# A change to a kernel

A Trainium2 kernel in raw Bass. Each change is traced through the code before it is run; then its result is given, and at the end why.

## The inputs

From the reference program:

~~~python
D_MODEL = 1024
BATCH = 1
SEQ = 1024
DEPTH = 2
N_MIXERS = 2
N_LAYERS_A = (DEPTH + 1) // 2
N_LAYERS_B = DEPTH // 2
D_FF = 4 * D_MODEL
EPS = 1e-6
CHUNK = 128
A_WIDTH = 2 * D_MODEL
A_GROUPS = 8
A_GROUP_DIM = A_WIDTH // A_GROUPS
B_HEADS = 16
B_HEAD_DIM = D_MODEL // B_HEADS
Q_BLOCK = 128
kernel_name = "hybrid_gmlp_stickbreaking_trunk"
_drawn_inputs = setup_inputs
def setup_inputs(seed: int = 0) -> dict:
    key = jax.random.key(seed)
    ks = jax.random.split(key, 16)
    f32 = jnp.float32
    def nrm(k, shape, scale):
        return jax.random.normal(k, shape, f32) * scale
    x = jax.random.normal(ks[0], (BATCH, SEQ, D_MODEL), f32)
    norm_mix_pre = 1.0 + nrm(ks[1], (DEPTH, D_MODEL), 0.02)
    norm_mix_post = 1.0 + nrm(ks[2], (DEPTH, D_MODEL), 0.02)
    norm_ffn_pre = 1.0 + nrm(ks[3], (DEPTH, D_MODEL), 0.02)
    norm_ffn_post = 1.0 + nrm(ks[4], (DEPTH, D_MODEL), 0.02)
    a_w_in = nrm(ks[5], (N_LAYERS_A, D_MODEL, 2 * A_WIDTH), D_MODEL ** -0.5)
    a_v_g = 1.0 + nrm(ks[6], (N_LAYERS_A, A_WIDTH), 0.02)
    a_v_b = nrm(ks[7], (N_LAYERS_A, A_WIDTH), 0.02)
    a_w_s = nrm(ks[8], (N_LAYERS_A, A_GROUPS, CHUNK, CHUNK), CHUNK ** -0.5)
    a_b_s = 1.0 + nrm(ks[9], (N_LAYERS_A, A_GROUPS, CHUNK), 0.01)
    a_w_out = nrm(ks[10], (N_LAYERS_A, A_WIDTH, D_MODEL), A_WIDTH ** -0.5)
    b_w_qkv = nrm(ks[11], (N_LAYERS_B, D_MODEL, 3 * D_MODEL), D_MODEL ** -0.5)
    b_w_out = nrm(ks[12], (N_LAYERS_B, D_MODEL, D_MODEL), D_MODEL ** -0.5)
    mlp_w1 = nrm(ks[13], (DEPTH, D_MODEL, D_FF), D_MODEL ** -0.5)
    mlp_w2 = nrm(ks[14], (DEPTH, D_FF, D_MODEL), D_FF ** -0.5)
    return {"x": x, "norm_mix_pre": norm_mix_pre, "norm_mix_post": norm_mix_post,
            "norm_ffn_pre": norm_ffn_pre, "norm_ffn_post": norm_ffn_post,
            "a_w_in": a_w_in, "a_v_g": a_v_g, "a_v_b": a_v_b, "a_w_s": a_w_s,
            "a_b_s": a_b_s, "a_w_out": a_w_out, "b_w_qkv": b_w_qkv, "b_w_out": b_w_out,
            "mlp_w1": mlp_w1, "mlp_w2": mlp_w2}
def setup_inputs(seed=0):
    import zlib
    import numpy as np
    out = dict(_drawn_inputs(seed))
    spreads = {}
    factors = {'norm_mix_post': 2.898,
     'norm_ffn_pre': 3.342,
     'norm_ffn_post': 10.38,
     'a_v_g': 33.901,
     'a_v_b': 33.476,
     'a_b_s': 49.698}
    for name, (base, spread) in spreads.items():
        noise = np.random.default_rng([zlib.crc32(name.encode()), seed]).standard_normal(out[name].shape)
        drawn = base * np.exp(spread * noise) if base else spread * noise
        out[name] = __import__('jax').numpy.asarray(drawn.astype(out[name].dtype))
    for name, factor in factors.items():
        out[name] = (out[name] * factor).astype(out[name].dtype)
    return out
~~~

## The kernel

This version passes the check below. Parts that the changes do not touch are left out, as marked.

~~~python
from contextlib import ExitStack
import concourse.bass as bass
import concourse.mybir as mybir
from concourse.alu_op_type import AluOpType as ALU
F32, F32R, BF16 = mybir.dt.float32, mybir.dt.float32r, mybir.dt.bfloat16
ACT = mybir.ActivationFunctionType
P = 128
D = 1024
TOK = 1024
NT = TOK // P
KT = D // P
FF = 4 * D
AW = 2 * D
GROUPS = 8
UC = 256
US = KT * UC
HALF = 512
HEADS, HD = 16, 64
# ... lines 19 to 21 left out
PASSES = ((0, 0), (0, 1), (1, 0))
CH_A, CH_M = AW // UC, FF // UC
U_V = 0
U_A = U_V + AW // UC
U_M0 = U_A + 2 * CH_A
U_V2 = U_M0 + 2 * CH_M
U_QK = U_V2 + D // UC
U_O = U_QK + 2 * D // UC
U_M1 = U_O + D // UC
U_END = U_M1 + 2 * CH_M
FI_V = 0
FI_A = FI_V + NT * AW // UC
FI_M0 = FI_A + 4 * CH_A
FI_V2 = FI_M0 + 4 * CH_M
FI_QK = FI_V2 + NT * D // UC
# ... lines 37 to 42 stand in the diff
BI_M0 = BI_A + 4 * CH_A + 16 * (CH_A - 1)
BI_M1 = BI_M0 + 16 * (CH_M - 1)
AI_A, AI_M0, AI_M1 = 0, 4 * CH_A, 4 * CH_A + 4 * CH_M
def wait(eng, sem, value):
# ... lines 47 to 52 stand in the diff
        with eng.Fori(1, n - 1) as i:
            emit(i)
    if n > 1:
        emit(n - 1)
def mix_item(c):
    return BI_A if isinstance(c, int) and c == 0 else c * 20 + (BI_A - 16)
def s_end(c, bi0, per, extra):
    return bi0 if isinstance(c, int) and c < 0 else c * per + (bi0 + extra + 16)
QP = NT // 2
# ... lines 62 to 70 left out
def build(nc, x, g_mix_pre, g_mix_post, g_ffn_pre, g_ffn_post, w_in, v_g, v_b, w_s, b_s, w_aout,
          w_qkv, w_bout, w1, w2, out):
    ctx = ExitStack()
    with ctx:
        def sem(name):
            return ctx.enter_context(nc.semaphore(name))
        place = [-(-nc.sbuf_base // 64) * 64]
        def at(name, shape, dt, offset=None):
            size = 4 if dt != BF16 else 2
            for s in shape[1:]:
                size *= s
            if offset is None:
                offset = place[0]
                place[0] += -(-size // 32) * 32
                assert place[0] <= 229344, (name, place[0])
            return nc.alloc_sbuf_tensor_at(name, shape, dt, offset=offset)
        hT = [at("hT_hi", [P, KT, TOK], F32R), at("hT_lo", [P, KT, TOK], F32R)]
        o_acc = place[0]
        acc = at("acc", [P, NT, D], F32)
        o_a = place[0]
        a_buf = [[at(f"a{b}_{s}", [P, 2, TOK], F32R) for s in ("hi", "lo")] for b in range(2)]
        stage = at("stage", [P, US], F32)
        wt = [[at(f"w{b}_{s}", [P, US], F32R) for s in ("hi", "lo")] for b in range(2)]
        vring = at("vring", [P, 2, NT, UC], F32, o_acc)
        v2ring = [at(f"v2ring{b}", [P, 4, NT, 2, HD], F32R, o_acc + b * 16384) for b in range(2)]
        q_st = [at(f"q_st{b}", [P, TOK], F32R, o_acc + b * 16384) for b in range(2)]
# ... lines 97 to 103 stand in the diff
        wsT = at("wsT", [P, GROUPS, 2, P], F32R)
        rs_bc = at("rs_bc", [P, GROUPS * P], F32)
        bs_bc = at("bs_bc", [P, GROUPS * P], F32)
        relu = [at(f"relu{b}", [P, HALF], F32, o_const + b * 2048) for b in range(2)]
        o_low = at("o_low", [HD, 2, HALF], F32, o_const)
        o_sum = at("o_sum", [P, 2, HALF], F32, o_const + 4096)
        o_scr = place[0]
        xt = [at(f"xt{b}", [P, D], F32) for b in range(4)]
# ... lines 112 to 115 left out
        vst = at("vst", [P, NT, UC], F32, o_scr)
        vn = [at("vn_hi", [P, NT, UC], F32R, o_scr + 8192), at("vn_lo", [P, NT, UC], F32R, o_scr + 16384)]
        ut = at("ut", [P, 4, HALF], F32, o_scr + 24576)
# ... lines 119 to 125 stand in the diff
        ident_bf = at("ident_bf", [P, P], BF16)
        mask_bf = at("mask_bf", [P, P], BF16)
# ... lines 128 to 131 left out
        stats = at("stats", [P, NT, AW // UC, 6], F32, o_mix)
# ... lines 133 to 140 left out
        psum = ctx.enter_context(nc.psum_tensor("psum", [P, 8, HALF], F32))
        z_ps = [psum[:, 2 * b:2 * b + 2, :].rearrange("p a n -> p (a n)") for b in range(2)]
        xres = [nc.dram_tensor(f"x_res{n}", (TOK, D), F32, kind="Internal").ap() for n in range(3)]
        v_dram = nc.dram_tensor("v_gelu", (AW // UC, P, NT * UC), F32, kind="Internal").ap()
# ... lines 145 to 151 left out
        unit_hi = sem("unit_hi")
        unit_ready = sem("unit_ready")
        front_psum = sem("front_psum")
        act_evac = sem("act_evac")
        dve_evac = sem("dve_evac")
        front_hi = sem("front_hi")
        hT_psum = sem("hT_psum")
# ... lines 159 to 164 stand in the diff
        consts = sem("consts")
        eps_set = sem("eps_set")
# ... lines 167 to 170 left out
        x_in = [sem(f"x_in{b}") for b in range(4)]
        g_in = sem("g_in")
        x_out = sem("x_out")
# ... lines 174 to 179 stand in the diff
        v_stats = sem("v_stats")
        v_out = [sem(f"v_out{b}") for b in range(2)]
        v_norm = sem("v_norm")
        v_sqrt = sem("v_sqrt")
        v_in = sem("v_in")
        vn_nat = sem("vn_nat")
        vn_hi = sem("vn_hi")
        vn_lo = sem("vn_lo")
        bb_set = sem("bb_set")
        gate = sem("gate")
        qk_out = [sem(f"qk_out{b}") for b in range(2)]
# ... lines 191 to 196 left out
        rows_set = sem("rows_set")
# ... lines 198 to 207 left out
        block = ctx.enter_context(nc.Block())
        def cols(w, c):
# ... lines 210 to 215 stand in the diff
        def _(sp):
            def unit(n, src, dst):
                wait(sp, unit_ready, n)
                sp.dma_start(dst, src).then_inc(unit_landed, 16)
            def load_x(b, t):
                if t >= 4:
                    if b < 4:
                        sp.wait_ge(pre, 2 * (NT * b + t - 3))
                    if b:
                        sp.wait_ge(x_out, 16 * (NT * (b - 1) + t - 3))
                elif t == 0:
                    wait(sp, pre, 2 * NT * b)
                    wait(sp, x_out, 16 * NT * (b - 1))
                sp.dma_start(xt[t % 4][:], x_from[b][t]).then_inc(x_in[t % 4], 16)
            def load_g(b):
                wait(sp, pre, 2 * NT * min(b, 4))
                if b:
                    g = (g_mix_post, g_ffn_post)[(b - 1) % 2][(b - 1) // 2:(b - 1) // 2 + 1, :]
                    sp.dma_start(gpost[:], g.to_broadcast([P, D])).then_inc(g_in, 16)
                if b < 4:
                    g = (g_mix_pre, g_ffn_pre)[b % 2][b // 2:b // 2 + 1, :]
                    sp.dma_start(gpre[:], g.to_broadcast([P, D])).then_inc(g_in, 16)
# ... lines 238 to 269 stand in the diff
            unit(U_V, cols(w_in, AW // UC), stage_c)
            for t in range(2, 4):
                load_x(0, t)
            boundary(0)
            unit(U_V + 1, cols(w_in, AW // UC + 1), stage_c)
            sp.dma_start(ws_nat[:], w_s.rearrange("g t s -> t g s")).then_inc(ws_in, 16)
            sp.dma_start(bs_bc[:], b_s.rearrange("(o g) t -> o (g t)", o=1).to_broadcast([P, GROUPS * P])).then_inc(vecs, 16)
            with nc.allow_non_contiguous_dma("two vectors of 2048 values"):
                sp.dma_start(vg_c[:], v_g.rearrange("o (c p) -> p (o c)", p=P)).then_inc(vecs, 16)
# ... lines 279 to 285 stand in the diff
            load_g(1)
            unit(U_M0, cols(w1[0], 0), stage_c)
            boundary(1)
            def mlp_rest(u0, layer):
                def load_up(c):
                    unit(u0 + 2 * c - 1, cols(w1[layer], c), stage_c)
                def step(i):
                    load_up(2 * i + 1)
# ... lines 294 to 310 left out
            def load_qk(h, b):
                wait(sp, z_done, h * NT - NT)
# ... lines 313 to 317 left out
            def load_v(h, b):
                wait(sp, av_done, h * GH - GH)
                sp.dma_start(v_st[b][:].rearrange("p t d -> p (t d)").bitcast(F32),
                             v2_dram[bass.ds(h, 1)].rearrange("o p f -> (o p) f").bitcast(F32)).then_inc(vh_in[b], 16)
# ... lines 322 to 350 left out
        def _(pool):
# ... lines 352 to 363 left out
            def lo(n, b):
                pool.wait_ge(unit_hi, n + 1)
                pool.tensor_tensor(wt[b][1][:], stage[:], wt[b][0][:].bitcast(F32), ALU.subtract).then_inc(unit_ready, 1)
# ... lines 367 to 371 left out
            with pool.Fori(1, (U_O + 2) // 2) as i:
                lo(2 * i, 0)
                lo(2 * i + 1, 1)
            def stick_mult(k, r):
# ... lines 376 to 379 left out
                pool.tensor_tensor(brk[m][e][:, c0:c1], brk[m][e][:, c0:c1], stick[m][e][:, c0 + 1:c1 + 1],
                                   ALU.mult).then_inc(a_done, 1)
# ... lines 382 to 388 stand in the diff
        def _(pe):
            def t_item(evac, fi, bank, ub, f, half):
                wait(pe, evac[0], fi - (3 + evac[1]))
                n = 0
                for k in range(KT):
                    for sw, sh in PASSES:
                        mm = pe.matmul(psum[:, bank, :], wt[ub][sw][:, k * UC + f * P:k * UC + (f + 1) * P],
# ... lines 396 to 399 left out
            def n_item(evac, fi, bank, ub, t, before=3, c0=0):
                if before is not None:
                    wait(pe, evac[0], fi - (before + evac[1]))
                n = 0
                for k in range(KT):
                    for sh, sw in PASSES:
                        mm = pe.matmul(psum[:, bank, c0:c0 + UC], hT[sh][:, k, t * P:(t + 1) * P],
                                       wt[ub][sw][:, k * UC:(k + 1) * UC],
# ... lines 408 to 420 stand in the diff
                for q in range(2):
                    wait(pe, hT_done, HB * b + 2 * t + q - 1)
                    for j in range(4):
                        k = 4 * q + j
                        mm = pe.transpose(psum[:, 2 + q, j * P:(j + 1) * P], h_nat[t % 2][:, k * P:(k + 1) * P], ident[:])
                    mm.then_inc(hT_psum, 1)
            def ready(n):
                pe.wait_ge(unit_ready, n + 1)
            ACT_EV, DVE_EV = (act_evac, 0), (dve_evac, FI_V2)
# ... lines 430 to 433 left out
            for t in range(NT):
                pe.wait_ge(hT_done, 2 * t + 2)
                n_item(ACT_EV, FI_V + t, 4 + t // 2, 0, t, None, (t % 2) * UC).then_inc(front_psum, 1)
# ... lines 437 to 439 left out
            for t in range(NT):
                n_item(ACT_EV, FI_V + NT + t, t % 4, 1, t, None if t < 4 else 3).then_inc(front_psum, 1)
                if t == 3:
                    pe.wait_ge(ws_masked, 1)
                    pe.wait_ge(act_evac, FI_V + NT)
                    for q in range(2):
                        for j in range(4):
                            mm = pe.transpose(psum[:, 4 + q, j * P:(j + 1) * P], ws_nat[:, 4 * q + j, :], ident[:])
                        mm.then_inc(back_psum, 1)
            for q in range(2):
                pe.wait_ge(back_evac, q + 1)
                for s in range(2):
                    mm = pe.matmul(psum[:, 6 + q, :], ones[:], wsT[:, 4 * q:4 * q + 4, s, :],
                                   start=(s == 0), stop=(s == 1))
                mm.then_inc(back_psum, 1)
            def n_units(evac, u0, fi0, i):
                for b in range(2):
                    ready(i * 2 + (u0 + b))
                    for t in range(NT):
                        n_item(evac, i * (2 * NT) + (fi0 + NT * b + t), t % 4, b, t).then_inc(front_psum, 1)
            with pe.Fori(1, AW // UC // 2) as i:
                n_units(ACT_EV, U_V, FI_V, i)
            def chunk_phase(u0, fi0, bi0, ai0, c_n, mix, tail, norm=None, gap=0):
                per = 20 if mix else 16
                def mixing(c, j):
                    half, f = j // 2, j % 2
                    bi = mix_item(c) + j
                    if j == 0:
                        pe.wait_ge(vn_lo, c + 1)
                    pe.wait_ge(back_evac, bi - 1)
                    for t in range(4 * half, 4 * half + 4):
                        bank, c0 = 4 + 2 * (j % 2) + (t % 4) // 2, (t % 2) * 2 * P
                        for sv in range(2):
                            mm = pe.matmul(psum[:, bank, c0:c0 + 2 * P], vn[sv][:, t, f * P:(f + 1) * P],
                                           wsT[:, bass.ds(c, 1)].rearrange("p g s n -> p (g s n)"),
                                           start=(sv == 0), stop=(sv == 1))
                    mm.then_inc(back_psum, 1)
                def up(c, first=False):
                    if first and norm is not None:
                        transposes(norm, NT - 2)
                    ready(u0 + 2 * c - (0 if first else 1))
                    if first and norm is not None:
                        pe.wait_ge(hT_done, HB * norm + NT)
                    for half in range(2):
                        if first and norm is not None and half:
                            pe.wait_ge(hT_done, HB * (norm + 1))
                        for f in range(2):
# ... lines 487 to 493 stand in the diff
                def behind_mix(j):
                    return {0: 1, 1: 2, 2: 2}.get(j, 3) if mix else 3
                def down(c, ab):
# ... lines 497 to 505 stand in the diff
                    up(2 * i + 1)
                    if isinstance(i, int) and i == c_n // 2 - 1:
                        return
                    down(2 * i, 0)
                    up(2 * i + 2)
# ... lines 511 to 534 stand in the diff
            for t in range(NT):
                before = 3 if t >= 4 else 1 if t < 2 else None
                n_item(DVE_EV, FI_V2 + NT + t, t % 4, 1, t, before).then_inc(front_psum, 1)
            with pe.Fori(1, D // UC // 2) as i:
                n_units(DVE_EV, U_V2, FI_V2, i)
            with pe.Fori(0, D // UC) as i:
                for b in range(2):
                    ready(i * 2 + (U_QK + b))
# ... lines 543 to 549 stand in the diff
                    pe.wait_ge(qk_in[hb], (i + k // (2 * NT)) * (6 * 16) + 6 * 16)
                wait(pe, brk_done, i * (2 * NT) + (k - 1))
                s = (tb + 1) * P
                for c0 in range(0, s, HALF):
                    c1 = c0 + max(2 * P, min(HALF, s - c0))
                    for n in range(2):
                        mm = pe.matmul(z_ps[zb][:, c0:c1], q_st[hb][:, tb * P:(tb + 1) * P], k_st[hb][n][:, c0:c1],
                                       start=(n == 0), stop=(n == 1 and c1 < s))
                mm = pe.matmul(z_ps[zb][:, s - P:s], ident_bf[:], mask_bf[:], start=False, stop=True)
                mm.then_inc(z_done, 1)
            def to_keys(i, n, g):
# ... lines 561 to 563 left out
                wait(pe, aT_lo, i * (2 * GH) + (gi - 1))
                for p in (2 * g, 2 * g + 1):
                    for e in range(2):
# ... lines 567 to 570 left out
                        mm = pe.transpose(psum[:, 4 + gi % 2, at_col:at_col + P], brk[m][e][:, col:col + P], ident[:])
                mm.then_inc(aT_psum, 1)
            def values(i, n, g):
# ... lines 574 to 576 left out
                if g == 0 and n % 2 == 0:
                    wait(pe, o_add, i * 4 + (n // 2 - 1))
                pe.wait_ge(aT_lo, i * (2 * GH) + (groups_before(n) + g + 1))
                for p in (2 * g, 2 * g + 1):
                    for s in range(2):
                        mm = pe.matmul(psum[:, 6 + m // 2, (m % 2) * 2 * P:(m % 2 + 1) * 2 * P],
                                       v_st[hb][:, 2 * m + 1 - p, :], aT[n % 2][s][:, p * 2 * P:(p + 1) * 2 * P],
                                       start=(p == 0 and s == 0), stop=(p == 2 * m + 1 and s == 1))
                mm.then_inc(av_done, 1)
            def att_step(i):
                first, last = isinstance(i, int) and i == 0, isinstance(i, int) and i == HEADS // 2 - 1
# ... lines 588 to 594 stand in the diff
                        scores(i, 2 * n + 4)
                    here = pair(n) + 1
                    before = 0 if first and n == 0 else pair(n - 1) + 1
                    for g in range(max(here, before)):
                        if g < here:
                            to_keys(i, n, g)
                        if g < before:
# ... lines 602 to 612 left out
            for u in range(D // UC):
                ready(U_O + u)
                last = u == D // UC - 1
                for t in range(NT):
                    before = 3 if not last or t < 2 else 1
                    n_item(DVE_EV, FI_O + u * NT + t, t % (2 if last else 4), u % 2, t, before).then_inc(front_psum, 1)
                    if last and t >= 2:
                        if t == 2:
                            pe.wait_ge(dve_evac, FI_M1 - NT - FI_V2)
                        transposes(3, t - 2)
            pe.wait_ge(dve_evac, FI_M1 - FI_V2)
            chunk_phase(U_M1, FI_M1, BI_M1, AI_M1, CH_M, False, None, norm=3, gap=ACT_GAP)
        @block.scalar
        def _(act):
            def hi(n, b):
                act.wait_ge(unit_landed, n * 16 + 16)
                act.activation(wt[b][0][:], stage[:], ACT.Copy).then_inc(unit_hi, 1)
            def square_m(b, t):
                n = NT * (b - 1) + t
                if b == 3:
                    act.wait_ge(dve_evac, FI_M1 - FI_V2 - NT + t + 1)
                else:
                    act.wait_ge(back_evac, TAIL[b] + 2 * t + 2)
                wait(act, m_sq, n)
                act.wait_ge(x_sq, NT * b + t if b < 4 else NT * 4)
                act.activation(junk[:], acc[:, t, :], ACT.Square, accum_out=ss[:, 0, t:t + 1]).then_inc(m_sq, 1)
                act.wait_ge(m_sq, n + 1)
                act.activation(rt[:, 0, t:t + 1], ss[:, 0, t:t + 1], ACT.Sqrt, bias=eps[:, 0:1], scale=1.0 / D).then_inc(m_rt, 1)
# ... lines 641 to 647 stand in the diff
                if b:
                    act.wait_ge(m_sq, n - NT + 1)
                act.activation(junk[:], xt[t % 4][:], ACT.Square, accum_out=ss[:, 1, t:t + 1]).then_inc(x_sq, 1)
                act.wait_ge(x_sq, n + 1)
                act.activation(rt[:, 1, t:t + 1], ss[:, 1, t:t + 1], ACT.Sqrt, bias=eps[:, 0:1], scale=1.0 / D).then_inc(x_rt, 1)
            def take_hi(b, t):
                for q in range(2):
                    act.wait_ge(hT_psum, HB * b + 2 * t + q + 1)
                    act.activation(hT[0][:, 4 * q:4 * q + 4, t * P:(t + 1) * P],
                                   psum[:, 2 + q, :].rearrange("p (k n) -> p k n", k=4), ACT.Copy).then_inc(front_hi, 1)
            def boundary(b, u_next=None, freed=None):
                for t in range(NT):
# ... lines 660 to 672 stand in the diff
                    take_hi(b, NT - 1)
                    act.wait_ge(*freed)
                    hi(u_next + 1, 1)
# ... lines 676 to 684 left out
            def v_store(u, b):
                act.dma_start(v_dram[bass.ds(u, 1)].rearrange("o p f -> (o p) f"),
                              vring[:, b].rearrange("p t f -> p (t f)")).then_inc(v_out[b], 16)
            for t in range(NT):
                act.wait_ge(front_psum, FI_V + t + (2 if t % 2 == 0 else 1))
# ... lines 690 to 694 left out
            for t in range(NT):
                act.wait_ge(front_psum, FI_V + NT + t + 1)
                act.activation(vring[:, 1, t, :], psum[:, t % 4, 0:UC], ACT.Gelu).then_inc(act_evac, 1)
                if t == 3:
                    for q in range(2):
                        act.wait_ge(back_psum, q + 1)
# ... lines 701 to 721 left out
            def gate_chunk(c, ab):
                if not (isinstance(c, int) and c == 0):
                    act.wait_ge(back_psum, s_end(c - 2, BI_A, 20, 8))
                    hi(c * 2 + U_A, 0)
                wait(act, vn_nat, c + 1)
                if not (isinstance(c, int) and c == 0):
                    act.wait_ge(back_psum, mix_item(c - 1) + 4)
                act.activation(vn[0][:], vst[:], ACT.Copy).then_inc(vn_hi, 1)
                def gelu(j):
                    act.wait_ge(front_psum, c * 4 + (FI_A + j + 1))
                    wait(act, ch_lo, c * 4 + (j - 3))
                    act.activation(ut[:, j, :], psum[:, j, :], ACT.Gelu).then_inc(act_evac, 1)
                def gated_hi(j):
                    act.wait_ge(back_evac, mix_item(c) + (j + 1))
                    act.wait_ge(back_psum, s_end(c - 2, BI_A, 20, 8))
                    act.activation(a_buf[ab][0][:, j % 2, (j // 2) * HALF:(j // 2 + 1) * HALF], ut[:, j, :],
                                   ACT.Copy).then_inc(ch_hi, 1)
                gelu(0)
                gelu(1)
# ... lines 741 to 749 stand in the diff
                    gate_chunk(0, 0)
                gate_chunk(2 * i + 1, 1)
                if not (isinstance(i, int) and i == CH_A // 2 - 1):
                    gate_chunk(2 * i + 2, 0)
            iterate(act, CH_A // 2, gate_step)
            boundary(1, U_M0, (back_psum, BI_M0))
            def mlp(u0, fi0, ai0, bi0, gap=0):
                def chunk(c, ab):
                    if not (isinstance(c, int) and c == 0):
                        act.wait_ge(back_psum, s_end(c - 2, bi0, 16, 0))
# ... lines 760 to 773 stand in the diff
                    chunk(2 * i + 1, 1)
                    if not (isinstance(i, int) and i == CH_M // 2 - 1):
                        chunk(2 * i + 2, 0)
                iterate(act, CH_M // 2, step)
            mlp(U_M0, FI_M0, AI_M0, BI_M0)
            boundary(2, U_V2, (back_psum, BI_M1))
            for u in range(D // UC):
                b = u % 2
                if u >= 2:
                    act.wait_ge(v2_out[b], 64 * (u // 2))
# ... lines 784 to 790 stand in the diff
                for j in range(4):
                    act.dma_start(v2_dram[4 * u + j].bitcast(F32),
                                  v2ring[b][:, j].rearrange("p t s d -> p (t s d)").bitcast(F32)).then_inc(v2_out[b], 16)
            def qk_step(i):
                for b in range(2):
                    if not (isinstance(i, int) and i == 0):
                        act.wait_ge(qk_out[b], i * 32)
                    for j in range(4):
                        act.wait_ge(front_psum, i * 8 + (FI_QK + 4 * b + j + 1))
                        act.activation(a_buf[b][0][:, j % 2, (j // 2) * HALF:(j // 2 + 1) * HALF], psum[:, j, :],
                                       ACT.Copy).then_inc(front_hi, 1)
                    hi(i * 2 + (U_QK + b + 2), b)
                    act.wait_ge(dve_evac, i * 8 + (FI_QK - FI_V2 + 4 * b + 4))
                    for s in range(2):
                        act.dma_start(qk_dram[s].rearrange("(u p) n -> p u n", p=P)[:, bass.ds(4 * i + 2 * b, 2), :].bitcast(F32),
                                      a_buf[b][s][:].bitcast(F32)).then_inc(qk_out[b], 16)
# ... lines 807 to 814 stand in the diff
                act.wait_ge(z_done, i * (2 * NT) + (k + 1))
                wait(act, a_done, i * (2 * NT) + (k - NT + 1))
                act.activation(stick[m][e][:, (1 - e) * P:(2 * m + 2) * P], z_ps[e][:, 0:(tb + 1) * P],
                               ACT.Sigmoid, scale=-SCALE).then_inc(keep_done, 1)
            def break_tile(i, k):
                _, m, e, tb = tile_of(k)
                wait(act, aT_psum, i * (2 * GH) + groups_before(k // 2 - QP + 1))
                act.activation(brk[m][e][:, (1 - e) * P:(2 * m + 2) * P], z_ps[e][:, 0:(tb + 1) * P],
                               ACT.Sigmoid, scale=SCALE).then_inc(brk_done, 1)
            def keys_hi(i, n, g):
                gi, c0 = groups_before(n) + g, P if g == 0 else 0
                act.wait_ge(aT_psum, i * (2 * GH) + (gi + 1))
                wait(act, av_done, i * (2 * GH) + groups_before(n - 1))
                act.activation(aT[n % 2][0][:, g * HALF + c0:(g + 1) * HALF], psum[:, 4 + gi % 2, c0:HALF],
                               ACT.Copy).then_inc(aT_hi, 1)
            def out_low(i, r):
                act.wait_ge(av_done, i * (2 * GH) + groups_before(2 * r + 2))
                wait(act, o_add, i * 4 + (r - 1))
                act.activation(o_low[:, r % 2, :], psum[HD:P, 6 + r % 2, :], ACT.Copy).then_inc(o_lo, 1)
            def out_hi(i, r):
# ... lines 835 to 837 left out
                act.activation(hT[0][h2 * HD:(h2 + 1) * HD, bass.ds(i, 1), g * HALF:(g + 1) * HALF],
                               o_sum[h2 * HD:(h2 + 1) * HD, g:g + 1, :], ACT.Copy).then_inc(o_hi, 1)
            def att_step(i):
                first, last = isinstance(i, int) and i == 0, isinstance(i, int) and i == HEADS // 2 - 1
                if first:
# ... lines 843 to 848 stand in the diff
                        if not (last and n >= 2 * QP - 2):
                            (keep_tile if g % 2 == 0 else break_tile)(i, 2 * n + 4 + g // 2)
# ... lines 851 to 859 left out
            for u in range(2, D // UC):
                act.wait_ge(front_psum, FI_O + (u - 1) * NT)
                hi(U_O + u, u % 2)
            boundary(3, U_M1, (front_psum, FI_M1))
            mlp(U_M1, FI_M1, AI_M1, BI_M1, ACT_GAP)
            boundary(4)
        @block.vector
# ... lines 867 to 881 stand in the diff
                dve.reciprocal(rstd[:, 1, t:t + 1], rt[:, 1, t:t + 1]).then_inc(pre, 1)
                dve.wait_ge(pre, 2 * n + 1)
                if b == 0 and t == 0:
                    dve.wait_ge(g_in, 16)
                wait(dve, hT_psum, HB * b + 2 * t - 2)
                dve.scalar_tensor_tensor(h_nat[t % 2][:], xt[t % 4][:], rstd[:, 1, t:t + 1], gpre[:], ALU.mult, ALU.mult).then_inc(pre, 1)
# ... lines 888 to 942 left out
            def gate_chunk(c, ab):
# ... lines 944 to 960 left out
                for j in range(4):
                    f = j % 2
                    bi = mix_item(c) + j
# ... lines 964 to 981 left out
            def gate_step(i):
                first = isinstance(i, int) and i == 0
# ... lines 984 to 992 left out
            def finish_tail(b):
                bi, per = TAIL[b], 20 if b == 1 else 16
# ... lines 995 to 1000 left out
            def mlp(ai0, bi0, r0):
                def chunk(c, ab):
                    for j in range(4):
                        dst = (slice(None), j % 2, slice((j // 2) * HALF, (j // 2 + 1) * HALF))
                        dve.wait_ge(ch_hi, c * 4 + (ai0 + j + 1))
                        dve.tensor_tensor(relu[j % 2][:], relu[j % 2][:], relu[j % 2][:], ALU.mult).then_inc(relu_sq, 1)
                        dve.wait_ge(relu_sq, c * 4 + (r0 + j + 1))
                        dve.tensor_tensor(a_buf[ab][1][dst], relu[j % 2][:], a_buf[ab][0][dst].bitcast(F32),
                                          ALU.subtract).then_inc(ch_lo, 1)
                def step(i):
                    first = isinstance(i, int) and i == 0
# ... lines 1012 to 1018 left out
                    s_part(2 * i + 1, bi0, 16, 0, False)
                iterate(dve, CH_M // 2, step)
            mlp(AI_M0, BI_M0, 0)
            boundary(2, finish_tail(2))
            for u in range(D // UC):
                b = u % 2
                for t in range(NT):
# ... lines 1026 to 1032 stand in the diff
                    for j in range(4):
                        dst = (slice(None), j % 2, slice((j // 2) * HALF, (j // 2 + 1) * HALF))
                        dve.wait_ge(front_hi, i * 8 + (hi_count[0] + 4 * b + j + 1))
                        ins = dve.tensor_tensor(a_buf[b][1][dst], psum[:, j, :], a_buf[b][0][dst].bitcast(F32), ALU.subtract)
                        ins.then_inc(dve_evac, 1)
            hi_count[0] += 4 * 2 * D // UC
            dve.wait_ge(x_out, 16 * NT * 2)
# ... lines 1040 to 1051 stand in the diff
                row = stick[m][e][:, (1 - e) * P:(2 * m + 2) * P][:, ::-1]
                dve.tensor_tensor_scan(row, row, row, 1.0, ALU.mult, ALU.bypass).then_inc(stick_done, 1)
            def keys_lo(i, n, g):
# ... lines 1055 to 1057 left out
                dve.tensor_tensor(aT[n % 2][1][dst], psum[:, 4 + gi % 2, c0:HALF],
                                  aT[n % 2][0][dst].bitcast(F32), ALU.subtract).then_inc(aT_lo, 1)
            def out_sum(i, r):
# ... lines 1061 to 1063 left out
                wait(dve, o_split, i * 4 + (r - 1))
                dve.tensor_tensor(o_sum[half, g, :], psum[0:HD, 6 + g, :], o_low[:, g, :], ALU.add).then_inc(o_add, 1)
            def out_lo(i, r):
# ... lines 1067 to 1069 left out
                dst = (half, bass.ds(i, 1), slice(g * HALF, (g + 1) * HALF))
                dve.tensor_tensor(hT[1][dst], o_sum[half, g:g + 1, :], hT[0][dst].bitcast(F32),
                                  ALU.subtract).then_inc(o_split, 1)
            def att_step(i):
                first, last = isinstance(i, int) and i == 0, isinstance(i, int) and i == HEADS // 2 - 1
# ... lines 1075 to 1080 stand in the diff
                    for g in range(4):
                        if more and g % 2 == 0:
# ... lines 1083 to 1092 left out
            def o_part(u, t):
                bank = t % (4 if u < D // UC - 1 else 2)
                dve.wait_ge(front_psum, FI_O + u * NT + t + 1)
# ... lines 1096 to 1106 left out
TAIL = {1: BI_A + 20 * (CH_A - 2) + 8, 2: BI_M0 + 16 * (CH_M - 2), 4: BI_M1 + 16 * (CH_M - 2)}
# ... lines 1108 to 1125 left out
~~~

## The check

Each version is built for the chip and then run in the instruction-level simulator with its race detector on. The run must end, and the outputs must be finite and agree with the reference within bounds. A version can fail by a data race, a semaphore race, a deadlock, NaN or inf, wrong values, a read of memory that it has not written, or a refusal by the build. The simulator fills memory that was never written with NaN and refuses most reads of bytes that still belong to an earlier tile.

## Change 1, to the kernel above

~~~diff
--- before.py
+++ after.py
@@ -37,6 +37,7 @@
 FI_O = FI_QK + 4 * 2 * D // UC
 FI_M1 = FI_O + NT * D // UC
 ACT_GAP = FI_M1 - FI_V2
+V2_FIRST = (0, 1, 4, 5, 6, 7, 0, 1)
 HB = 2 * NT
 BI_SET = 0
 BI_A = BI_SET + 4
@@ -47,6 +48,8 @@
     if isinstance(value, int) and value <= 0:
         return
     eng.wait_ge(sem, value)
+def post_steps(b, t):
+    return 3 * NT * (b - 1) - (NT if b > 3 else 0) + (2 if b == 3 else 3) * (t + 1)
 def iterate(eng, n, emit):
     emit(0)
     if n > 2:
@@ -97,7 +100,8 @@
         k_st = [[at(f"k_st{b}{s}", [P, TOK], F32R, o_acc + b * 16384 + 4096 * (s + 1)) for s in range(2)]
                 for b in range(2)]
         v_st = [at(f"v_st{b}", [P, NT, 2 * HD], F32R, o_acc + b * 16384 + 12288) for b in range(2)]
-        brk = [[at(f"brk{m}{e}", [P, (2 * m + 2) * P], F32, o_a + (m * (m + 1) + e * (m + 1)) * 1024)
+        o_brk = [o_a + m * (m + 1) * 1024 for m in range(3)] + [o_a + 16384 - P * 4]
+        brk = [[at(f"brk{m}{e}", [P, (2 * m + 2) * P], F32, o_brk[m] + e * (m + 1) * 1024)
                 for e in range(2)] for m in range(QP)]
         ws_nat = at("ws_nat", [P, GROUPS, P], F32, o_a)
         o_const = place[0]
@@ -119,7 +123,7 @@
         bb = at("bb", [P, 2, P], F32, o_scr + 32768)
         aT = [[at(f"aT{q}_{s}", [P, (4 - q) * HALF], F32R, o_scr + q * 16384 + n * (4 - q) * 2048)
                for n, s in enumerate(("hi", "lo"))] for q in range(2)]
-        o_stick = {0: o_a + 20480 + 8256, 1: o_scr + 28672, 2: o_const + 8192, 3: o_a + 20480}
+        o_stick = {0: o_a + 12288, 1: o_scr + 28672, 2: o_const + 8192, 3: o_a + 16384 - P * 4 + 8192}
         stick = [[at(f"stick{m}{e}", [P, (2 * m + 2) * P + 8], F32, o_stick[m] + e * ((m + 1) * 1024 + 32))
                   for e in range(2)] for m in range(QP)]
         ident = at("ident", [P, P], F32)
@@ -159,6 +163,7 @@
         hT_done = sem("hT_done")
         back_psum = sem("back_psum")
         back_evac = sem("back_evac")
+        tail_first = sem("tail_first")
         ch_hi = sem("ch_hi")
         ch_lo = sem("ch_lo")
         relu_sq = sem("relu_sq")
@@ -174,6 +179,7 @@
         m_sq = sem("m_sq")
         m_rt = sem("m_rt")
         post = sem("post")
+        x_add = sem("x_add")
         x_sq = sem("x_sq")
         x_rt = sem("x_rt")
         pre = sem("pre")
@@ -210,6 +216,11 @@
             return w.rearrange("(k p) f -> p k f", p=P)[:, :, bass.ds(c * UC, UC)]
         def rws(w, c):
             return w.rearrange("(r p) n -> p r n", p=P)[:, bass.ds(c * 2, 2), :]
+        def x_new(eng, b, t):
+            if b == 3:
+                eng.wait_ge(x_add, t + 1)
+            else:
+                eng.wait_ge(post, post_steps(b, t))
         stage_c = stage[:].rearrange("p (k f) -> p k f", k=KT)
         stage_r = stage[:].rearrange("p (r n) -> p r n", r=2)
         @block.sync
@@ -238,32 +249,37 @@
             def boundary(b):
                 for t in range(NT):
                     if b:
-                        wait(sp, post, 3 * (NT * (b - 1) + t + 1))
+                        x_new(sp, b, t)
                         sp.dma_start(x_to[b][t], xt[t % 4][:]).then_inc(x_out, 16)
                     if t + 4 < NT:
                         load_x(b, t + 4)
-            def chunks(u0, c_n, up, up_col, down, scratch_v=False):
-                def load_up(c):
-                    unit(u0 + 2 * c - (0 if isinstance(c, int) and c == 0 else 1), cols(up, c + up_col), stage_c)
-                    if scratch_v:
-                        wait(sp, vn_lo, c)
-                        if isinstance(c, int) and c == 0:
-                            for b in range(2):
-                                wait(sp, v_out[b], 16 * AW // UC // 2)
-                            wait(sp, pre, 2 * NT)
-                            wait(sp, hT_psum, HB)
-                        sp.dma_start(vst[:].rearrange("p t f -> p (t f)"),
-                                     v_dram[bass.ds(c, 1)].rearrange("o p f -> (o p) f")).then_inc(v_in, 16)
+            def gmlp_units():
+                def up(c):
+                    unit(U_A + 2 * c - (0 if isinstance(c, int) and c == 0 else 1), cols(w_in, c), stage_c)
+                def load_v(c):
+                    wait(sp, vn_lo, c)
+                    if isinstance(c, int) and c == 0:
+                        for b in range(2):
+                            wait(sp, v_out[b], 16 * AW // UC // 2)
+                        wait(sp, pre, 2 * NT)
+                        wait(sp, hT_psum, HB)
+                    sp.dma_start(vst[:].rearrange("p t f -> p (t f)"),
+                                 v_dram[bass.ds(c, 1)].rearrange("o p f -> (o p) f")).then_inc(v_in, 16)
                 def step(i):
                     if isinstance(i, int) and i == 0:
-                        load_up(0)
-                    load_up(2 * i + 1)
-                    unit(u0 + 2 + 4 * i, rws(down, 2 * i), stage_r)
-                    if not (isinstance(i, int) and i == c_n // 2 - 1):
-                        load_up(2 * i + 2)
-                        unit(u0 + 4 + 4 * i, rws(down, 2 * i + 1), stage_r)
-                iterate(sp, c_n // 2, step)
-                unit(u0 + 2 * c_n - 1, rws(down, c_n - 1), stage_r)
+                        up(0)
+                        up(1)
+                        load_v(0)
+                    else:
+                        up(2 * i + 1)
+                    load_v(2 * i + 1)
+                    unit(U_A + 2 + 4 * i, rws(w_aout, 2 * i), stage_r)
+                    if not (isinstance(i, int) and i == CH_A // 2 - 1):
+                        up(2 * i + 2)
+                        load_v(2 * i + 2)
+                        unit(U_A + 4 + 4 * i, rws(w_aout, 2 * i + 1), stage_r)
+                iterate(sp, CH_A // 2, step)
+                unit(U_A + 2 * CH_A - 1, rws(w_aout, CH_A - 1), stage_r)
             load_x(0, 0)
             load_g(0)
             load_x(0, 1)
@@ -279,7 +295,7 @@
                 sp.dma_start(vb_c[:], v_b.rearrange("o (c p) -> p (o c)", p=P)).then_inc(vecs, 16)
             with sp.Fori(2, AW // UC) as u:
                 unit(U_V + u, cols(w_in, u + AW // UC), stage_c)
-            chunks(U_A, CH_A, w_in, 0, w_aout, scratch_v=True)
+            gmlp_units()
             wait(sp, ch_lo, AI_A + 4 * CH_A)
             for t in range(4):
                 load_x(1, t)
@@ -382,7 +398,14 @@
             with pool.Fori(0, HEADS // 2) as i:
                 for k in range(2 * NT):
                     stick_mult(k, i * (2 * NT))
-            with pool.Fori((U_O + 2) // 2, U_END // 2) as i:
+            for n in range(U_O + 2, U_M1 + 1):
+                lo(n, n % 2)
+            for t in range(NT):
+                pool.wait_ge(post, post_steps(3, t))
+                pool.wait_ge(x_in[t % 4], 16 * (2 * 3 + t // 4 + 1))
+                pool.tensor_tensor(xt[t % 4][:], acc[:, t, :], xt[t % 4][:], ALU.add).then_inc(x_add, 1)
+            lo(U_M1 + 1, 1)
+            with pool.Fori(U_M1 // 2 + 1, U_END // 2) as i:
                 lo(2 * i, 0)
                 lo(2 * i + 1, 1)
         @block.tensor
@@ -408,13 +431,13 @@
                                        start=(n == 0), stop=(n == 3 * KT - 1))
                         n += 1
                 return mm
-            def s_item(bi, bank, parts, t, n2, read=3):
-                wait(pe, back_evac, bi - read)
-                todo = [(ab, ub, r, sa, sw) for ab, ub in parts for r in range(2) for sa, sw in PASSES]
-                for n, (ab, ub, r, sa, sw) in enumerate(todo):
-                    mm = pe.matmul(psum[:, 4 + bank, :], a_buf[ab][sa][:, r, t * P:(t + 1) * P],
+            def s_chunk(j, ab, ub, start=True, stop=True):
+                t, n2 = j // 2, j % 2
+                for n in range(6):
+                    r, (sa, sw) = n // 3, PASSES[n % 3]
+                    mm = pe.matmul(psum[:, 4 + j % 4, :], a_buf[ab][sa][:, r, t * P:(t + 1) * P],
                                    wt[ub][sw][:, r * D + n2 * HALF:r * D + (n2 + 1) * HALF],
-                                   start=(n == 0), stop=(n == len(todo) - 1))
+                                   start=(start and n == 0), stop=(stop and n == 5))
                 return mm
             def transposes(b, t):
                 pe.wait_ge(pre, 2 * (NT * b + t + 1))
@@ -487,7 +510,7 @@
                             j = 2 * half + f
                             t_item((act_evac, gap), c * 4 + (fi0 + j), j, 0 if first else 1, f, half).then_inc(front_psum, 1)
                             if mix:
-                                for item in ((), (0, 1), (2,), (3,))[j]:
+                                for item in (((), (), (0, 1), (2, 3)) if first else ((), (0, 1), (2,), (3,)))[j]:
                                     mixing(c, item)
                             if first and norm is not None and j == 0:
                                 transposes(norm, NT - 1)
@@ -497,9 +520,8 @@
                     ready(u0 + 2 * c + 2)
                     pe.wait_ge(ch_lo, c * 4 + (ai0 + 4))
                     for j in range(16):
-                        bi = c * per + (bi0 + j + (8 if mix else 0))
-                        mm = s_item(bi, j % 4, [(ab, 0)], j // 2, j % 2, behind_mix(j))
-                        mm.then_inc(back_psum, 1)
+                        wait(pe, back_evac, c * per + (bi0 + j + (8 if mix else 0)) - behind_mix(j))
+                        s_chunk(j, ab, 0).then_inc(back_psum, 1)
                 def step(i):
                     if isinstance(i, int) and i == 0:
                         up(0, first=True)
@@ -511,24 +533,40 @@
                     down(2 * i + 1, 1)
                 iterate(pe, c_n // 2, step)
                 c = c_n - 2
+                def first_chunk(j):
+                    wait(pe, back_evac, c * per + (bi0 + j + (8 if mix else 0)) - behind_mix(j))
+                    return s_chunk(j, 0, 0, stop=False)
+                def second_chunk(j):
+                    s_chunk(j, 1, 1, start=False).then_inc(back_psum, 1)
                 ready(u0 + 2 * c + 2)
+                pe.wait_ge(ch_lo, ai0 + 4 * c_n - 4)
+                for j in range(4):
+                    first_chunk(j)
                 ready(u0 + 2 * c + 3)
                 pe.wait_ge(ch_lo, ai0 + 4 * c_n)
-                for t in range(NT):
-                    for n2 in range(2):
-                        bi = c * per + (bi0 + 2 * t + n2 + (8 if mix else 0))
-                        mm = s_item(bi, (2 * t + n2) % 4, [(0, 0), (1, 1)], t, n2, behind_mix(2 * t + n2))
-                        mm.then_inc(back_psum, 1)
-                    if tail is not None and t >= 2:
+                for j in range(4):
+                    second_chunk(j)
+                for t in range(2, NT - 1):
+                    for j in (2 * t, 2 * t + 1):
+                        first_chunk(j)
+                        second_chunk(j)
+                    if tail is not None:
                         transposes(tail, t - 2)
+                first_chunk(2 * NT - 2)
+                first_chunk(2 * NT - 1).then_inc(tail_first, 1)
+                second_chunk(2 * NT - 2)
+                second_chunk(2 * NT - 1)
+                if tail is not None:
+                    transposes(tail, NT - 3)
             chunk_phase(U_A, FI_A, BI_A, AI_A, CH_A, True, 1)
             chunk_phase(U_M0, FI_M0, BI_M0, AI_M0, CH_M, False, 2, norm=1)
             transposes(2, NT - 2)
             pe.wait_ge(act_evac, FI_V2)
+            pe.wait_ge(back_evac, BI_M1)
             ready(U_V2)
             for t in range(NT):
                 pe.wait_ge(hT_done, 2 * HB + 2 * t + 2)
-                n_item(DVE_EV, FI_V2 + t, t % 2, 0, t, 1).then_inc(front_psum, 1)
+                n_item(DVE_EV, FI_V2 + t, V2_FIRST[t], 0, t, None if t < 6 else 5).then_inc(front_psum, 1)
                 if t == 1:
                     transposes(2, NT - 1)
             ready(U_V2 + 1)
@@ -543,7 +581,6 @@
                     for j in range(4):
                         t_item(DVE_EV, i * 8 + (FI_QK + 4 * b + j), j, b, j % 2, j // 2).then_inc(front_psum, 1)
             pe.wait_ge(dve_evac, FI_O - FI_V2)
-            pe.wait_ge(back_evac, BI_M1)
             def scores(i, k):
                 hb, _, zb, tb = tile_of(k)
                 if tb == 0:
@@ -588,7 +625,7 @@
                 if first:
                     for k in range(4):
                         scores(0, k)
-                    pe.wait_ge(rows_set, 12)
+                    pe.wait_ge(rows_set, 4)
                 for n in range(2 * QP):
                     more = not (last and n >= 2 * QP - 2)
                     if more:
@@ -641,7 +678,7 @@
             def square_x(b, t):
                 n = NT * b + t
                 if b:
-                    act.wait_ge(post, 3 * (n - NT + 1))
+                    x_new(act, b, t)
                 else:
                     act.wait_ge(x_in[t % 4], 16 * (t // 4 + 1))
                 wait(act, x_sq, n)
@@ -660,13 +697,13 @@
                     if b == 3 and t == 0:
                         act.wait_ge(front_psum, FI_O + 3 * NT)
                         hi(u_next, 0)
-                    if b in (1, 2) and t == NT - 1:
-                        act.wait_ge(*freed)
-                        hi(u_next, 0)
                     square_m(b, t)
                     if b < 4:
                         if t >= 2:
                             take_hi(b, t - 2)
+                        if b in (1, 2) and t == NT - 2:
+                            act.wait_ge(tail_first, b)
+                            hi(u_next, 0)
                         square_x(b, t)
                 if b < 4:
                     take_hi(b, NT - 2)
@@ -741,9 +778,14 @@
                 gated_hi(0)
                 gelu(2)
                 gated_hi(1)
+                last = isinstance(c, int) and c == CH_A - 1
+                if last:
+                    act.wait_ge(front_psum, FI_A + 4 * CH_A)
+                    hi(c * 2 + (U_A + 1), 1)
                 gelu(3)
                 gated_hi(2)
-                hi(c * 2 + (U_A + 1), 1)
+                if not last:
+                    hi(c * 2 + (U_A + 1), 1)
                 gated_hi(3)
             def gate_step(i):
                 if isinstance(i, int) and i == 0:
@@ -760,14 +802,14 @@
                         hi(c * 2 + u0, 0)
                     for j in range(4):
                         act.wait_ge(front_psum, c * 4 + (fi0 + j + 1))
+                        if j == 3 and not (isinstance(c, int) and c == 0):
+                            hi(c * 2 + (u0 + 1), 1)
                         wait(act, ch_lo, c * 4 + (ai0 + j - 1))
                         act.activation(relu[j % 2][:], psum[:, j, :], ACT.Relu).then_inc(act_evac, 1)
                         act.wait_ge(act_evac, c * 4 + (fi0 - gap + j + 1))
                         act.wait_ge(back_psum, s_end(c - 2, bi0, 16, 0))
                         act.activation(a_buf[ab][0][:, j % 2, (j // 2) * HALF:(j // 2 + 1) * HALF], relu[j % 2][:],
                                        ACT.Square).then_inc(ch_hi, 1)
-                    if not (isinstance(c, int) and c == 0):
-                        hi(c * 2 + (u0 + 1), 1)
                 def step(i):
                     if isinstance(i, int) and i == 0:
                         chunk(0, 0)
@@ -784,7 +826,7 @@
                 for t in range(NT):
                     act.wait_ge(front_psum, FI_V2 + u * NT + t + 1)
                     act.activation(v2ring[b][:, :, t, 0, :],
-                                   psum[:, t % (4 if u else 2), 0:UC].rearrange("p (h d) -> p h d", h=4),
+                                   psum[:, t % 4 if u else V2_FIRST[t], 0:UC].rearrange("p (h d) -> p h d", h=4),
                                    ACT.Copy).then_inc(front_hi, 1)
                 hi(U_V2 + u + 2, b)
                 act.wait_ge(dve_evac, (u + 1) * NT)
@@ -807,8 +849,7 @@
             qk_step(0)
             with act.Fori(1, D // UC) as i:
                 qk_step(i)
-            for b in range(2):
-                act.wait_ge(qk_out[b], 32 * (2 * D // UC) // 2)
+            act.wait_ge(qk_out[0], 32 * (2 * D // UC) // 2)
             act.wait_ge(x_out, 16 * NT * 2)
             def keep_tile(i, k):
                 _, m, e, tb = tile_of(k)
@@ -843,6 +884,7 @@
                     for k in range(4):
                         keep_tile(0, k)
                         break_tile(0, k)
+                    act.wait_ge(qk_out[1], 32 * (2 * D // UC) // 2)
                 for n in range(2 * QP):
                     out = None if n % 2 == 0 or (first and n == 1) else (i, n // 2 - 1) if n > 1 else (i - 1, 3)
                     for g in range(4):
@@ -867,15 +909,17 @@
         def _(dve):
             def post_norm(b, t):
                 n = NT * (b - 1) + t
+                before = post_steps(b, t - 1)
                 dve.wait_ge(m_rt, n + 1)
                 dve.reciprocal(rstd[:, 0, t:t + 1], rt[:, 0, t:t + 1]).then_inc(post, 1)
-                dve.wait_ge(post, 3 * n + 1)
+                dve.wait_ge(post, before + 1)
                 if t == 0:
                     dve.wait_ge(g_in, 16 * (1 + 2 * (b - 1) + 2) if b < 4 else 16 * 8)
                 dve.scalar_tensor_tensor(acc[:, t, :], acc[:, t, :], rstd[:, 0, t:t + 1], gpost[:], ALU.mult, ALU.mult).then_inc(post, 1)
-                dve.wait_ge(post, 3 * n + 2)
-                dve.wait_ge(x_in[t % 4], 16 * (2 * b + t // 4 + 1))
-                dve.tensor_tensor(xt[t % 4][:], acc[:, t, :], xt[t % 4][:], ALU.add).then_inc(post, 1)
+                if b != 3:
+                    dve.wait_ge(post, before + 2)
+                    dve.wait_ge(x_in[t % 4], 16 * (2 * b + t // 4 + 1))
+                    dve.tensor_tensor(xt[t % 4][:], acc[:, t, :], xt[t % 4][:], ALU.add).then_inc(post, 1)
             def pre_norm(b, t):
                 n = NT * b + t
                 dve.wait_ge(x_rt, n + 1)
@@ -1026,7 +1070,7 @@
                     hi_count[0] += 1
                     dve.wait_ge(front_hi, hi_count[0])
                     dve.tensor_tensor(v2ring[b][:, :, t, 1, :],
-                                      psum[:, t % (4 if u else 2), 0:UC].rearrange("p (h d) -> p h d", h=4),
+                                      psum[:, t % 4 if u else V2_FIRST[t], 0:UC].rearrange("p (h d) -> p h d", h=4),
                                       v2ring[b][:, :, t, 0, :].bitcast(F32), ALU.subtract).then_inc(dve_evac, 1)
             with dve.Fori(0, D // UC) as i:
                 for b in range(2):
@@ -1040,12 +1084,13 @@
             for b in range(2):
                 for s in range(2):
                     dve.memset(aT[b][s][:, 0:P].bitcast(F32), 0.0).then_inc(rows_set, 1)
-            for b in range(2):
-                dve.wait_ge(qk_out[b], 32 * (2 * D // UC) // 2)
-            for m in range(QP):
+            def ones_column(m):
                 for e in range(2):
                     dve.memset(stick[m][e][:, (2 * m + 2) * P:(2 * m + 2) * P + 1], 1.0).then_inc(rows_set, 1)
-            dve.wait_ge(rows_set, 4 + 2 * QP)
+            dve.wait_ge(qk_out[0], 32 * (2 * D // UC) // 2)
+            for m in range(QP - 1):
+                ones_column(m)
+            dve.wait_ge(rows_set, 4 + 2 * (QP - 1))
             def sticks(i, k):
                 _, m, e, tb = tile_of(k)
                 dve.wait_ge(keep_done, i * (2 * NT) + (k + 1))
@@ -1075,6 +1120,9 @@
                 if first:
                     for k in range(4):
                         sticks(0, k)
+                    dve.wait_ge(qk_out[1], 32 * (2 * D // UC) // 2)
+                    ones_column(QP - 1)
+                    dve.wait_ge(rows_set, 4 + 2 * QP)
                 for n in range(2 * QP):
                     more = not (last and n >= 2 * QP - 2)
                     out = None if n % 2 == 0 or (first and n == 1) else (i, n // 2 - 1) if n > 1 else (i - 1, 3)
~~~

### Trace

1. Hunks in the diff's order.
- `V2_FIRST` is a PSUM bank list. `post_steps` counts increments of `post`.
- `brk` and `stick` offsets inside `a_buf`.
- New semaphores `tail_first` and `x_add`. `x_new` waits on `x_add` for b=3 and on `post` otherwise.
- SP: `boundary` uses `x_new`. `gmlp_units` replaces `chunks` (stage, `vst`, unit numbers).
- Pool: units 70 to 103 regrouped, plus eight adds into `xt` reading `acc`.
- PE: `s_chunk` in place of `s_item`; chunk 0's mixing moved; tail split into first and second halves (banks 4-7, `wt[0]`, `wt[1]`); V2 banks; the `back_evac` wait moved; `rows_set` 12 to 4.
- ACT: `square_x` wait; early `hi` in the boundary, gate chunk 7 and `mlp`; V2 banks; `qk_out` waits split.
- DVE: `post_norm` without the add for b=3; V2 banks; `ones_column` and the `qk_out` split.

2. Constants. U_A=8, U_M0=24, U_V2=56, U_QK=60, U_O=68, U_M1=72, U_END=104. FI_A=64, FI_M0=96, FI_V2=160, FI_QK=192, FI_O=224, FI_M1=256. BI_A=4, BI_M0=148, BI_M1=388.

3. Layout. Each `a_buf` tensor is 8192 bytes, so a0 is o_a+0..16384 and a1 is 16384..32768. brk0 is 0..2048, brk1 2048..6144, brk2 6144..12288. stick0 is 2 x 1056 bytes, 12288..14400. brk3 starts at 15872 and ends at 24064; stick3 is 24064..32320, below `stage`. Nothing overlaps. Does brk3 touch a0? Its first 512 bytes do, but `break_tile` writes e=0 from column `(1 - e) * P` = 128, which is byte 16384. Every printed write to m=3 therefore lands in a1. The columns `to_keys` reads are partly left out; columns 0..127 of an e=0 `brk` are not written by the printed `break_tile` under either layout.

4. `qk_out` split. One half receives 4 steps x 2 DMAs x 16 = 128, which equals `32 * (2 * D // UC) // 2`. ACT waits for `qk_out[0]`, then handles k=0..3. `tile_of` is left out, but the width `(tb + 1) * P` against `(1-e)*P:(2m+2)*P` gives tb=2m+e, so these are m=0 and 1 in a0 (stick1 lies in o_scr). `act.wait_ge(qk_out[1], ...)` precedes k=4, and m=3 begins at k=4. DVE sets ones for m=0..2 after `qk_out[0]`, and m=3 after `qk_out[1]`. Closed.

5. `rows_set`. Four aT memsets, six ones, then two more. Does the scan signal before the ones are written? DVE waits for 4+6=10 before `sticks(0, 0)` and for 12 before k=4, so each `stick_done` is ordered behind its ones column. PE's wait for 4 covers the aT zeros, which DVE writes first. The Pool wait in `stick_mult` is left out; `stick_done` carries this order if it is that wait.

6. `post`. b=1 runs 3..24, b=2 27..48, b=3 50..64 by twos, b=4 67..88. `post_steps(b, -1)` gives 0, 24, 48 and 64, matching the actual increments: two per t at b=3, three elsewhere.

7. Pool add. It waits `post` for 48+2(t+1), emitted when `acc[:, t, :]` has been scaled, and `x_in[t % 4]` for 16*(7 + t//4), the count DVE used at b=3. All three operands are F32 in SBUF, which GpSimd may access. Readers of the new `xt`: SP through `x_add`; ACT through `x_new`; DVE `pre_norm` through `x_rt`, which follows ACT's square of that `xt`. Can DVE overwrite `acc` for the last MLP while Pool reads it? `pre_norm(3, 7)` waits `x_rt`, behind x_add 8. The order inside DVE's `boundary` is left out; if it ends before `mlp`, as its call position indicates, this is ordered.

8. Pool order. Before: 70..103. Now lo(70), lo(71), lo(72), eight adds, lo(73, 1), then Fori(37, 52) for 74..103. None is lost and the parities hold. ACT issues hi(72) at b=3, t=0 and hi(73) at the end of the boundary, after all `square_x`. Pool at the adds waits only on DVE and loads; lo(73) needs hi(73), which needs the adds already done. No cycle.

9. `gmlp_units`. Unit order 8, 9, v0, v1, 10, 11, v2, 12; then 13, v3, 14, 15, v4, 16; last 23. The old order differed only in v0 before 9. Unit 9 waits `unit_ready` 9, meaning lo(8) and hi(8). hi(8) is in left-out ACT lines; `gate_chunk(0)` skips it, so it precedes that chunk, whose `vn_nat` wait is the first printed ACT wait that needs v0. hi(9) sits inside gate_chunk(0), but SP issues v0 without waiting for it. Closed on printed lines.

10. Mixing of chunk 0. Mix 0 waits back_evac 3, mix 1 waits 4, mix 2 waits 5 (mix 0's banks 4,5 evacuated), mix 3 waits 6. Front items 64..67 wait act_evac 61..64, all from V, so moving them ahead of mixing needs no gelu. Closed.

11. Early `hi`. In gate chunk 7, ACT waits front_psum 96, the last product using `wt[1]`, then writes unit 23. Could PE need a later gelu to reach 96? Front 95 waits act_evac 92, and mix 2 before it waits for mix 0's evacuation, fed by gelu(0), already issued. In `mlp`, j=3 waits front_psum c*4+fi0+4, so `wt[1]` is finished likewise. The unit loads need only the previous `lo`.

12. PE tail. For A the tail base is 6*20+12=132, mixes of chunk 7 being 128..131. first_chunk(0) waits 131, j=1 131, j=2 132, j=3 132: banks 4,5 are clear after mix 2 and banks 6,7 after mix 3. Four groups are open at once, but in four banks; the Trainium skill's PSUM page confines the clear of a start to the output's own bank, so the partial sums survive. j=4 waits base+1, so item 0 in its bank is evacuated. j=14 waits base+11 and j=15 base+12, covering items 10 and 11. back_psum still rises in order j=0..15.

13. `tail_first`. It rides on the last matmul of first_chunk(15); the TensorE page says matmuls complete in program order, so all `wt[0]` reads are over. Second chunks use `wt[1]`. Values 1 and 2 match `tail_first, b`. Does ACT at t=6 block PE? PE must pass transposes(b, 4), needing pre for t=4 and hT_done through t=3. ACT's square_x(4) and take_hi(3) came earlier, at t=4 and t=5. Evacuations of items 10 and 11 need nothing that ACT issues after that `hi`. Closed.

14. V2 banks 0,1,4,5,6,7,0,1. `back_evac` 388 is reached after the phase's 16 tail items (372+16), none of which needs V2; so banks 4-7 are clear. t=6 waits dve_evac 1 and t=7 waits 2, clearing banks 0 and 1; ACT's read precedes since DVE waits `front_hi`. Transposes(2, 7) use banks 2,3. Unit 57: t=0 waits 7, t=1 waits 8; t=2,3 take banks 2,3 after hT_done 48 waited at V2 t=7; t=4 waits 9. ACT and DVE use the same list. Can PE hang at t=6? ACT leaves boundary 2 after transposes(2, 7), issued at t=1, then evacuates item 0. The removed later wait on 388 is implied by the new one.

15. Forecast. No fault was found. The riskiest access is Pool's `xt` add beside `acc` reuse, closed by `x_new` in `square_x` followed by DVE's `x_rt` wait. What remains open is left-out code: DVE's boundary order, hi(8) and the `stick_mult` wait. The version should pass.

Verdict before the run: it passes the check (chance of passing: 86 in 100).

### Result

The version passed the check.

## Why change 1 passed

A near version failed with a data race:

~~~text
RaceCondition: Single-core race (core 0)
WRITE(stick31_113) without proper synchronization with prior op READ(stage_56) which is Pool instruction #83, but this WRITE is only synchronized with Pool instructions through #82.
Prior Instruction I-724 :  PL TensorTensor wait:S[unit_hi]>=R[Pool_tmp_721] out=[dt.float32r@w1_lo_60_set:[[2048, 128], [1, 2048]]] in=[dt.float32@stage_56_set:[[2048, 128], [1, 2048]], dt.float32@w1_hi_59_set:[[2048, 128], [1, 2048]]] op=AluOpType.subtract  update:S[unit_ready]++1
Current Instruction I-13711 : DVE Memset out=[dt.float32@stick31_113_set+1024:[[1032, 128], [1, 1]]] mode=Const constant=1065353216  update:S[rows_set]++1
~~~

From that version to this one:

~~~diff
--- before.py
+++ after.py
@@ -101,5 +101,5 @@
                 for b in range(2)]
         v_st = [at(f"v_st{b}", [P, NT, 2 * HD], F32R, o_acc + b * 16384 + 12288) for b in range(2)]
-        o_brk = [o_a + m * (m + 1) * 1024 for m in range(3)] + [o_a + 16384]
+        o_brk = [o_a + m * (m + 1) * 1024 for m in range(3)] + [o_a + 16384 - P * 4]
         brk = [[at(f"brk{m}{e}", [P, (2 * m + 2) * P], F32, o_brk[m] + e * (m + 1) * 1024)
                 for e in range(2)] for m in range(QP)]
@@ -124,5 +124,5 @@
         aT = [[at(f"aT{q}_{s}", [P, (4 - q) * HALF], F32R, o_scr + q * 16384 + n * (4 - q) * 2048)
                for n, s in enumerate(("hi", "lo"))] for q in range(2)]
-        o_stick = {0: o_a + 12288, 1: o_scr + 28672, 2: o_const + 8192, 3: o_a + 16384 + 8192}
+        o_stick = {0: o_a + 12288, 1: o_scr + 28672, 2: o_const + 8192, 3: o_a + 16384 - P * 4 + 8192}
         stick = [[at(f"stick{m}{e}", [P, (2 * m + 2) * P + 8], F32, o_stick[m] + e * ((m + 1) * 1024 + 32))
                   for e in range(2)] for m in range(QP)]
~~~

The tightest place is the packing of m=3 between a0 and `stage`. Each `a_buf` tensor is 8192 bytes, so a0 ends at o_a+16384 and `stage` starts at o_a+32768.

The near version put brk3 at o_a+16384 and stick3 at o_a+24576. Its e=1 part then ran from 28704 to 32832, 64 bytes into `stage`. `ones_column` writes column 1024, byte 32800, which is inside `stage`. The message names that write, `stick31_113_set+1024`, against the Pool subtract of I-724 reading `stage_56`. That Pool read is likely the last low half before attention, unit 69; the message prints no unit. The wait on `qk_out` does not reach that subtract: the message has the write ordered behind the Pool only through #82, and the subtract is #83.

`- P * 4` in both offsets moves the pair down 512 bytes: brk3 is 15872..24064, stick3 24064..32320, and the ones column of e=1 sits at byte 32288. The 512 bytes that now lie in a0 are columns 0..127 of the e=0 tile. `break_tile` starts at `(1 - e) * P`, byte 16384, so its writes stay in a1; the Pool's columns are left out. stick0 ends at 14400.

The rule comes from the message: bytes shared under two names need an order between two accesses to them when at least one of the two is a write.

On a chip. No chip run of this version is shown, and a pass in the simulator leaves that open.

The trace in hindsight. The forecast was right. Step 3 decided it: it placed stick3 at 24064..32320, below `stage`, and tied the a0 overlap to `break_tile`'s first column. Step 3's "Every printed write to m=3 therefore lands in a1" goes further than the print: the Pool multiply into `brk[m][e][:, c0:c1]` is printed too, and its `c0` and `c1` are left out. Step 15 ranked the Pool `xt` add as riskiest, while the near run broke at the `stage` edge that step 3 had closed. The pass settles for the simulator the doubts over DVE's boundary order, hi(8) and the `stick_mult` wait; steps 5, 7 and 9 rested partly on those left-out lines.

To carry over. When hand-placed SBUF tensors are repacked, add up the padded end of the last one against the next buffer's start, and check that any overlap is confined to columns that the accesses skip, or that there is an order between the accesses to the shared bytes when at least one of them is a write.
